# A change to a kernel

A Trainium2 kernel in raw Bass. Each change is traced through the code before it is run; then its result is given, and at the end why.

## The inputs

From the reference program:

~~~python
D_MODEL = 1024
BATCH = 1
SEQ = 512
DEPTH = 2
CHUNK = 64
N_META = 16
N_EVEN = (DEPTH + 1) // 2
N_ODD = DEPTH // 2
EPS = 1e-6
D_FF = 4 * D_MODEL
HG_HEADS = 4
HG_K = 128
HG_V = (D_MODEL // 2) // HG_HEADS
HG_KW = HG_HEADS * HG_K
HG_VW = HG_HEADS * HG_V
MLA_HEADS = 4
NOPE = 128
ROPE = 64
V_DIM = (D_MODEL // 2) // MLA_HEADS
QK_DIM = NOPE + ROPE
Q_RANK = 256
KV_RANK = 256
ROPE_THETA = 10000.0
Q_BLOCK = 128
IN_SPLITS = (HG_KW, 2 * HG_KW, 2 * HG_KW + HG_VW, 2 * HG_KW + 2 * HG_VW,
             2 * HG_KW + 2 * HG_VW + Q_RANK, 2 * HG_KW + 2 * HG_VW + Q_RANK + KV_RANK)
IN_COLS = 2 * HG_KW + 2 * HG_VW + Q_RANK + KV_RANK + ROPE
POOL_WINDOWS = (2, 4, 8, 16)
POOL_GROUPS = len(POOL_WINDOWS)
POOL_G = D_MODEL // POOL_GROUPS
DEPTH_2 = 1
N_MEM = 256
N_MIXERS = 3
MIXER_W = D_MODEL
GDN_DK = 128
GDN_DV = 128
GDN_HEADS = MIXER_W // GDN_DV
GDN_KW = GDN_HEADS * GDN_DK
GDN_VW = GDN_HEADS * GDN_DV
GDN_QKV = 2 * GDN_KW + GDN_VW
CONV_K = 4
ML_DQK = 64
def setup_inputs(seed=0):
    out = dict(first_inputs(seed))
    for name, value in second_inputs(seed + 1).items():
        if name != "x":
            out[name + "_2"] = value
    return out
def setup_inputs(seed=0):
    import zlib
    import numpy as np
    out = dict(_drawn_inputs(seed))
    spreads = {}
    factors = {'mlp_norm': 2.962,
     'hgrn_out_norm': 21.592,
     'mla_q_a_norm': 8.0,
     'mla_kv_a_norm': 8.0,
     'q_norm': 8.0,
     'k_norm': 8.0,
     'mem_norm_2': 26.268,
     'norm_pre_mix_2': 2.854,
     'norm_post_mix_2': 27.687,
     'norm_pre_ffn_2': 17.197,
     'norm_post_ffn_2': 37.112,
     'gdn_out_norm_2': 54.472,
     'pool_scale': 3.38}
    for name, (base, spread) in spreads.items():
        noise = np.random.default_rng([zlib.crc32(name.encode()), seed]).standard_normal(out[name].shape)
        drawn = base * np.exp(spread * noise) if base else spread * noise
        out[name] = __import__('jax').numpy.asarray(drawn.astype(out[name].dtype))
    for name, factor in factors.items():
        out[name] = (out[name] * factor).astype(out[name].dtype)
    return out
~~~

## The kernel

This version passes the check below. Parts that the changes do not touch are left out, as marked.

~~~python
import math
from contextlib import ExitStack
import concourse.bass as bass
import numpy as np
from concourse import mybir
F32 = mybir.dt.float32
LNEXP = "natural_log_exp_and_others"
FR = mybir.dt.float32r
U32 = mybir.dt.uint32
ALU = mybir.AluOpType
ACT = mybir.ActivationFunctionType
AXX = mybir.AxisListType.X
P = 128
D = 1024
KT = D // P
META = 16
SEQ = 512
L = META + SEQ
# ... lines 19 to 22 left out
NOPE, ROPE, RANK = 128, 64, 256
QK = NOPE + ROPE
# ... lines 25 to 27 left out
LEVELS = 7
MT = 4 * META
UNITS = HEADS * NCH
NMEM = 256
# ... lines 32 to 34 left out
FREE = 1
# ... lines 36 to 38 left out
VEC = {}
# ... lines 40 to 43 left out
    VEC[_n] = _at
    _at += _w
NVEC = _at
# ... lines 47 to 55 left out
BLOCK0, TILE0 = {}, {}
# ... lines 57 to 72 left out
ADDS = [7, 7, 6, 7, 6, 6, 0, 6]
SUMS = [1, 1, 1, 1, 1, 1, KT, 1]
# ... lines 75 to 82 left out
def build(nc, xT, memT, W, vecs_d, masks_d, rope_d, gates_d, out):
    ctx = ExitStack()
    with ctx:
# ... lines 86 to 108 left out
        H = place("H", [P, KT, L], F32)
# ... lines 110 to 113 left out
        R = [place(f"R{c}", [P, L], F32) for c in range(2)]
        SQ = [place(f"SQ{c}", [P, L], F32) for c in range(2)]
        R2 = place("R2", [P, L], F32)
        L2R = [R[1], R2]
        vecs = place("vecs", [P, NVEC], F32)
        masks = place("masks", [P, LEVELS + 5, P], F32)
        zero = place("zero", [P, 1], F32)
        eps = place("eps", [P, 1], F32)
# ... lines 122 to 125 left out
        ones = masks[:, LEVELS + 2, :]
# ... lines 127 to 159 left out
        RL, SB, TD = [RL0, RL1], [SB0, SB1], [SB0, SB1]
# ... lines 161 to 181 left out
        def total(m):
            return total_a if m < 5 else total_b
# ... lines 184 to 208 left out
        FH, FL, FO, GA0, GA1, GS0, GS1, GC0, GC1 = region(
            S0, ("FH", [P, 11, L], FR), ("FL", [P, 11, L], FR), ("FO", [P, KT, L], F32), ("GA0", [P, L], F32),
            ("GA1", [P, L], F32), ("GS0", [P, L], F32), ("GS1", [P, L], F32), ("GC0", [P, L], F32), ("GC1", [P, L], F32))
        GA, GS, GC = [GA0, GA1], [GS0, GS1], [GC0, GC1]
        ps = ctx.enter_context(nc.psum_tensor("ps", [P, 8, 512], F32))
# ... lines 214 to 218 left out
        tile_done = sem("tile_done")
        evac = [sem(f"evac{c}") for c in range(2)]
        consts_in, vecs_in, rope_in = sem("consts_in"), sem("vecs_in"), sem("rope_in")
        x_in = [sem(f"x_in{c}") for c in range(4)]
        zero_set = sem("zero_set")
        h_final, sq_done, sq_added = sem("h_final"), sem("sq_done"), sem("sq_added")
        sq_summed, r_ready = sem("sq_summed"), sem("r_ready")
        uh_done, u_done, r2_done = sem("uh_done"), sem("u_done"), sem("r2_done")
        relu2_done, hh_done, hid_done = sem("relu2_done"), sem("hh_done"), sem("hid_done")
        out_done = sem("out_done")
        passed = sem("passed")
        X = {n: sem("hg_" + n) for n in ("silu", "f", "d", "k", "lt", "lth", "ltl", "D", "E", "dk", "eb", "EQ", "A", "am", "vt",
                                         "vtc", "kd", "qb", "kt", "ktc", "st", "S", "o", "osq", "on", "or", "og", "oh",
                                         "end")}
        MX = {n: sem("meta_" + n) for n in ("pe", "act", "dve")}
        M = {n: sem("mla_" + n) for n in ("qa", "ksq", "kx", "kturn", "ks", "rope", "sq", "sum", "cn", "chi", "r", "c", "q", "qsum",
                                          "rr", "x", "turn", "s", "sc", "max", "exp", "p", "t", "tc", "pv", "o", "oh",
                                          "end")}
        N = {n: sem(n) for n in ("mem_sq", "mem_sum", "mem_r", "mem_hi", "mem_lo", "mem_vt", "mem_vtc", "dd",
                                 "conv", "conv_silu", "ab", "ab_row", "ab_in", "ab_hi", "ab_lo", "ab_x", "ab_ln", "ab_g", "ab_exp",
                                 "l2_sq", "l2_sum", "l2_r", "l2_done", "ma_s", "ma_o",
                                 "ma_end", "om_hi", "om_lo", "y_t", "f_silu", "f_hh",
                                 "f_hid", "y_out")}
        G = {n: sem("gd_" + n) for n in ("clear", "gb", "dec", "kk", "w", "inv", "vt", "vtc", "kt", "kg", "kq", "pt",
                                         "base", "a", "ac", "p", "up", "ks", "r", "qs", "qc", "y", "yc", "kv", "st",
# ... lines 244 to 248 left out
            v = (ap if len(ap.shape) == 2 else ap).rearrange("p (b s m) -> p b s m", s=2, m=m)
            return v[:, :, 0, :], v[:, :, 1, :]
        def evacuated(t):
            return evac[t % 2], t // 2 + 1 + FREE
        from_one = [N["conv_silu"]] + evac
        block = ctx.enter_context(nc.Block())
        @block.sync
        def _(sp):
            sp.dma_start(H[:, 0:2, :], xT[:, 0:2, :]).then_inc(x_in[0], 16)
            sp.dma_start(vecs[:, :], vecs_d).then_inc(vecs_in, 16)
# ... lines 259 to 267 stand in the diff
                sp.wait_ge(*ready)
                sp.dma_start(raw[s % NB][:, :, :], W[s]).then_inc(raw_in[s % NB], 16)
            def refills(first, last):
                with sp.Fori(first // NB, last // NB) as i:
                    for c in range(NB):
                        sp.wait_ge(w_lo, NB * i + c - NB + 1)
                        sp.dma_start(raw[c][:, :, :], W[bass.ds(NB * i + c, 1), :, :, :].rearrange("a p s e -> p (a s) e")
                                     ).then_inc(raw_in[c], 16)
            gin, end = BLOCK0["gin"] // SLOT + NB, BLOCK0["wout2"] // SLOT + NB
            refills(NB, gin // NB * NB)
            for s in range(gin // NB * NB, gin):
                refill(s, w_lo, s - NB + 1)
            sp.wait_ge(h_final, 16)
            sp.dma_start(spill, H[:, :, META:L]).then_inc(x_in[0], 16)
            for s in range(gin, end):
                refill(s, tile_done, TILE0["gin"] + s - gin + 1)
            sp.wait_ge(G["o"], 8)
            sp.dma_start(H[:, :, META:L], spill).then_inc(x_in[1], 16)
            full = -(-end // NB) * NB
# ... lines 287 to 296 stand in the diff
            pool.memset(eps[:, :], EPS).then_inc(zero_set, 1)
            pool.wait_ge(zero_set, 2)
            pool.wait_ge(N["ab_in"], 16)
            pool.tensor_tensor(ABH[:, :, :], ABW[:, :, :], zero[:, 0:1].rearrange("p (a b) -> p a b", a=1
                               ).to_broadcast([P, KT, 16]), ALU.add).then_inc(N["ab_hi"], 1)
            pool.wait_ge(N["ab_hi"], 1)
            pool.tensor_tensor(ABL[:, :, :], ABW[:, :, :], ABH[:, :, :].bitcast(F32), ALU.subtract
                               ).then_inc(N["ab_lo"], 1)
            for y in range(2 * HEADS):
                pool.wait_ge(M["q"], y + 1)
                a = SQ[y % 2][0:ROPE, :]
                pool.tensor_tensor(a, a, (SR[y % 2] if y < HEADS else KSQ)[:, :], ALU.add).then_inc(M["qa"], 1)
            pool.wait_ge(N["conv"], 24)
            pool.wait_ge(N["conv_silu"], 24 + FREE)
# ... lines 311 to 313 left out
            pool.wait_ge(tile_done, TILE0["wout2"])
# ... lines 315 to 319 left out
            for e in range(KT):
                pool.wait_ge(N["y_t"], e + 1)
                he = H[:, e, META:L]
                pool.tensor_tensor(he, he, GT[e % 2][:, META:L], ALU.add).then_inc(h_final, 1)
        @block.tensor
        def _(pe):
            class Stream:
                pos, tile, slots, tiles = 0, 0, 0, 0
            st = Stream()
            def take():
                s, b = st.pos // SLOT, st.pos % SLOT
                if b == 0:
                    pe.wait_ge(w_lo, s + 1 + st.slots)
                st.pos += 1
                gin = BLOCK0["gin"] <= st.pos - 1 < BLOCK0["wout2"]
                return whi[s % NB][:, b, :], (rlo if gin else wlo)[s % NB][:, b, :]
            def passes(dst, wh, wl, xh, xl, start, stop_):
                for n, (a, b) in enumerate(((wh, xh), (wh, xl), (wl, xh))):
                    mm = pe.matmul(dst, a, b, start=start and n == 0, stop=stop_ and n == 2)
                return mm
            def loop(n, blocks, tiles, body):
                assert blocks % (NB * SLOT) == 0 and tiles % 2 == 0
                pos, tile = st.pos, st.tile
# ... lines 343 to 348 left out
            def tile(ks, n, xh, xl, m=P, before=None, mid=None):
                t = st.tile
                pe.wait_ge(evac[t % 2], t // 2 + FREE + st.tiles // 2)
                dst = psum(t, n, m)
                for k in range(ks):
                    if before:
                        before(k)
                    wh, wl = take()
                    if n == L:
                        a, b = tok(xh(k), n), tok(xl(k), n)
                        for h in range(2):
                            mm = passes(dst[:, h, :], wh[:, 0:m], wl[:, 0:m], a[:, h, :], b[:, h, :], k == 0,
                                        k == ks - 1)
                    else:
                        mm = passes(dst, wh[:, 0:m], wl[:, 0:m], tok(xh(k), n), tok(xl(k), n), k == 0, k == ks - 1)
                    if mid and k == ks // 2 - 1:
                        mid()
                mm.then_inc(tile_done, 1)
                st.tile += 1
            def split_input(m):
                return lambda k: pe.wait_ge(u_done, 8 * (m - (m > 5)) + k + 1)
            def norm_sum(m):
                def ones_product(x, start, stop):
                    if m >= 3:
                        return pe.matmul(ps[:, 4, :], ones, x[:, META:L], start=start, stop=stop)
                    for h in range(2):
                        mm = pe.matmul(ps[:, 4 + h, 0:HALF], ones, x[:, h * HALF:(h + 1) * HALF], start=start, stop=stop)
                    return mm
                pe.wait_ge(sq_added, sum(ADDS[:m + 1]))
                mm = ones_product(total(m), True, ADDS[m] == KT - 1)
                if ADDS[m] < KT - 1:
                    pe.wait_ge(sq_done, KT * (m + 1))
                    mm = ones_product(SQ[1], False, True)
                mm.then_inc(sq_summed, 1)
            def norm_part(m, k):
                pe.wait_ge(sq_done, KT * m + k + 1)
                pe.matmul(ps[:, 4, :], ones, SQ[k % 2][:, META:L], start=k == 0, stop=k == KT - 1
                          ).then_inc(sq_summed, 1)
            def u(k):
                return UH[:, k, :]
            def ul(k):
                return UL[:, k, :]
            def mlp(m, n, layer):
                def quarter(q, first=False):
                    for j in range(8):
                        tile(KT, n, u, ul, before=split_input(m - 1) if j == 0 else None)
                    for e in range(8):
# ... lines 396 to 398 left out
                        tile(8, n, lambda f: HH[:, f, :], lambda f: HL[:, f, :], before=hid_wait)
# ... lines 400 to 416 left out
            def hgrn_decays(h, half):
                pe.wait_ge(X["ltl"], h + 1)
                if half:
                    pe.wait_ge(X["E"], LEVELS * h + 4)
                elif h:
                    pe.wait_ge(X["E"], LEVELS * h)
# ... lines 423 to 426 left out
                mm.then_inc(X["D"], 1)
            def hgrn_sums(h):
# ... lines 429 to 432 left out
                mm.then_inc(X["D"], 1)
            def hgrn_scores(h, l):
# ... lines 435 to 437 left out
                else:
                    pe.wait_ge(X["EQ"], LEVELS * h + l)
# ... lines 440 to 459 left out
            def hgrn_states(h):
# ... lines 461 to 463 left out
                mm.then_inc(X["st"], 1)
# ... lines 465 to 477 left out
            def hgrn_norm(h):
                pe.wait_ge(X["osq"], h + 1)
                pe.wait_ge(X["S"], h + 1)
                pe.matmul(ps[:, 6, :], ones, ZH[:, 12 + h, META:L], start=True, stop=True).then_inc(X["on"], 1)
# ... lines 482 to 509 left out
            def meta_norm():
                pe.wait_ge(MX["act"], 5)
                pe.matmul(ps[:, 7, MT:2 * MT], ones, MSQR[:, :], start=True, stop=True).then_inc(MX["pe"], 1)
            def hgrn():
# ... lines 514 to 517 left out
                for h in range(HEADS):
# ... lines 519 to 551 left out
                        hgrn_keys_turned(0)
                    else:
                        hgrn_states(h)
                    if h + 1 < HEADS:
                        hgrn_decays(h + 1, 0)
                    if h == 0:
                        meta_outputs()
                    hgrn_scores(h, 7)
                    if h == 0:
# ... lines 561 to 571 stand in the diff
                if k % 2 == 0:
                    wh, wl = take()
                c = ROPE * (k % 2)
                for h in range(2):
                    mm = passes(psum(t, L, ROPE)[:, h, :], wh[:, c:c + ROPE], wl[:, c:c + ROPE],
                                tok(u(k), L)[:, h, :], tok(ul(k), L)[:, h, :], k == 0, k == KT - 1)
            mm.then_inc(tile_done, 1)
            st.tile += 1
            def z_tile(x, mid=None):
                assert st.tile == FT["z%d" % x]
                tile(KT, L, u, ul, mid=mid)
            def csum(x):
                pe.wait_ge(M["sq"], x + 1)
                for g in range(2):
                    mm = pe.matmul(ps[:, 4 + 2 * (x // 2) + g, 0:HALF], ones, SQ[x % 2][:, g * HALF:(g + 1) * HALF],
                                   start=x % 2 == 0, stop=x % 2 == 1)
                mm.then_inc(M["sum"], 1)
# ... lines 589 to 603 left out
            for h in range(HEADS):
                tile(2, L, lambda k: CHI[:, k, :], lambda k: CLO[:, k, :])
                t = st.tile
                pe.wait_ge(evac[t % 2], t // 2 + FREE)
                wh, wl = take()
# ... lines 609 to 613 left out
                mm.then_inc(tile_done, 1)
# ... lines 615 to 648 left out
            for c in range(NCH):
                t, (q0, n, _) = st.tile, span(c)
                pe.wait_ge(evac[t % 2], t // 2 + FREE)
# ... lines 652 to 655 left out
                mm.then_inc(tile_done, 1)
# ... lines 657 to 747 left out
            pe.wait_ge(*evacuated(TILE0["memkv"] + 6))
            pe.wait_ge(*evacuated(TILE0["memkv"] + 7))
# ... lines 750 to 767 left out
            def gate_sums():
                pe.wait_ge(N["ab_g"], 1)
                pe.matmul(ps[:, 7, 128:160], upper, AB[:, 0, :], start=True, stop=True)
                pe.matmul(ps[:, 7, 160:192], ones, AB[:, 0, :], start=True, stop=True).then_inc(N["ab"], 1)
# ... lines 772 to 781 left out
            def head_norm(y, bank):
# ... lines 783 to 793 left out
                pe.matmul(ps[:, bank, :], ones, SQ[y % 2][:, META:L], start=True, stop=True).then_inc(N["l2_sum"], 1)
# ... lines 795 to 817 left out
            def values_turned(j):
                c, g = j // 2, j % 2
                if j == 0:
                    pe.wait_ge(N["conv_silu"], 24 + FREE)
# ... lines 822 to 824 left out
            def between(j):
                def hook(k):
                    if (j, k) == (1, 0):
                        gate_sums()
                    if (j, k) == (9, 4):
                        head_norm(0, 4)
                        head_norm(1, 5)
                    if (j, k) == (10, 2):
                        head_norm(2, 6)
                        head_norm(3, 7)
                    if (j, k) == (12, 0):
                        decay(0)
                        decay(1)
                    if (j, k) == (12, 6):
                        decay(2)
                        decay(3)
                    if (j, k) == (15, 2):
                        head_norm(4, 4)
                        head_norm(5, 5)
                    if (j, k) == (16, 0):
                        head_norm(6, 6)
                        head_norm(7, 7)
                    if (j, k) == (18, 0):
                        decay(4)
                        decay(5)
                    if (j, k) == (18, 6):
                        decay(6)
                        decay(7)
                    if (j, k) == (19, 4):
                        keys(0)
                        keys(1)
                    if (j, k) == (20, 2):
                        keys(2)
                        keys(3)
                    if (j, k) == (21, 2):
                        keys(4)
                        keys(5)
                    if (j, k) == (22, 2):
                        keys(6)
                        keys(7)
                    if 25 <= j < 29 and k == 0:
                        head_norm(8 + 2 * (j - 25), 4)
                        head_norm(9 + 2 * (j - 25), 5)
                    if 28 <= j and k == 4:
                        values_turned(j - 28)
                return hook
# ... lines 871 to 962 left out
            def state_keys(c, g):
                pe.wait_ge(G["st"], 2 * (c - 1) + g + 1)
# ... lines 965 to 1029 left out
                        pe.wait_ge(G["lo"], 8)
                return hook
            for e in range(KT):
                tile(12, SEQ, lambda k: OMH[:, k, :] if k < HEADS else YH[:, k - HEADS, :],
                     lambda k: OML[:, k, :] if k < HEADS else YL[:, k - HEADS, :], before=mixed(e))
            norm_sum(5)
            def first_input(k):
                norm_part(6, k)
                split_input(6)(k)
# ... lines 1039 to 1050 stand in the diff
                if ready:
                    act.wait_ge(*ready)
                if ADDS[m]:
                    if k >= 3:
                        act.wait_ge(sq_added, sum(ADDS[:m]) + k - 2)
                elif k >= 2:
                    act.wait_ge(sq_summed, sum(SUMS[:m]) + k - 1)
                dst = SQ[k % 2] if k or not ADDS[m] else total(m)
                c = META if m >= 3 else 0
                act.activation(dst[:, c:L], src[:, c:L], ACT.Square).then_inc(sq_done, 1)
            def rstd(m, n=D):
                act.wait_ge(sq_summed, sum(SUMS[:m + 1]))
                r = R[m % 2]
                if m >= 3:
                    r = r[:, META:L]
                    act.activation(r, ps[:, 4, :], ACT.Ln, bias=eps[:, 0:1], scale=1.0 / n)
                else:
                    r = r[:, :]
                    act.activation(tok(r, L), ps[:, 4:6, 0:HALF], ACT.Ln, bias=eps[:, 0:1], scale=1.0 / n)
                act.drain()
                act.activation(r, r, ACT.Exp, scale=-0.5).then_inc(r_ready, 1)
            def hi(m, k, vec):
                g = vecs[:, VEC[vec] + k:VEC[vec] + k + 1]
                c = META if m >= 3 else 0
                act.activation(UH[:, k, c:L], H[:, k, c:L], ACT.Copy, scale=g).then_inc(uh_done, 1)
            class Head:
                slot = 0
            def weights_hi(t, tiles=0, slots=0, to=None):
                to = to or min(END_OF[t] // SLOT + NB, NSLOTS)
                while Head.slot < to:
                    s = Head.slot
                    act.wait_ge(raw_in[s % NB], slots * (16 // NB) + 16 * (s // NB + 1))
                    if s >= NB:
                        act.wait_ge(tile_done, last_tile(s - NB) + 1 + tiles)
                    act.activation(whi[s % NB][:, :, :], raw[s % NB][:, :, :], ACT.Copy).then_inc(w_hi, 1)
                    Head.slot += 1
            act.preload_act_table_set(LNEXP)
            act.wait_ge(vecs_in, 16)
            act.wait_ge(zero_set, 2)
            for k in range(KT):
                if k % 2 == 0:
                    act.wait_ge(x_in[k // 2], 16)
                hi(0, k, "mix0")
# ... lines 1094 to 1102 stand in the diff
            def c_square(x):
                if x >= 2:
                    act.wait_ge(M["sum"], x - 1)
                act.wait_ge(*evacuated(FT["c%d" % x]))
                act.activation(SQ[x % 2][:, :], CZ[:, x, :], ACT.Square).then_inc(M["sq"], 1)
            def c_rstd(x):
                r = (R2, R[1])[x]
                act.wait_ge(M["sum"], 2 * x + 2)
                act.activation(tok(r[:, :], L), ps[:, 4 + 2 * x:6 + 2 * x, 0:HALF], ACT.Ln, bias=eps[:, 0:1],
                               scale=1.0 / RANK)
                act.drain()
                act.activation(r[:, :], r[:, :], ACT.Exp, scale=-0.5).then_inc(M["r"], 1)
            def c_hi(x):
                act.wait_ge(M["cn"], x + 1)
                act.activation(CHI[:, x, :], CZ[:, x, :], ACT.Copy).then_inc(M["chi"], 1)
# ... lines 1118 to 1125 left out
            act.activation(KSQ[:, :], KR[:, :], ACT.Square).then_inc(M["ksq"], 1)
# ... lines 1127 to 1134 left out
            def head_square(y):
                if y >= 2:
                    act.wait_ge(M["qsum"], y - 1)
                if y < HEADS:
                    act.wait_ge(*evacuated(FT["qn%d" % y]))
                    act.wait_ge(*evacuated(FT["qr%d" % y]))
                    act.activation(SR[y % 2][:, :], QR[:, y, :], ACT.Square)
# ... lines 1142 to 1144 left out
                act.activation(SQ[y % 2][:, :], a, ACT.Square).then_inc(M["q"], 1)
            def head_rstd(y):
# ... lines 1147 to 1153 left out
                act.activation(a, a, ACT.Exp, scale=-0.5).then_inc(M["rr"], 1)
                if y + 2 < 2 * HEADS:
                    head_square(y + 2)
            def values_out(c):
                t, n = FT["vt%d" % c], META if c == 0 else P
                act.wait_ge(tile_done, t + 1)
                act.activation(VT[0:n, c, :], psum(t, SEQ, n), ACT.Copy).then_inc(evac[t % 2], 1)
# ... lines 1161 to 1181 left out
            def exps(x):
# ... lines 1183 to 1187 left out
                act.activation(PP[x % 2][0:n, 0:nk], flat[0:n, 2048:2048 + nk], ACT.Exp, bias=stat[0:n, j:j + 1],
                               scale=QK ** -0.5, accum_out=stat[0:n, 8 + j:9 + j]).then_inc(M["exp"], 1)
# ... lines 1190 to 1200 left out
            def output(x):
# ... lines 1202 to 1204 left out
                act.activation(QN[:, h, q0:q0 + n], flat[:, 3584:3584 + n], ACT.Copy).then_inc(M["o"], 1)
            def hgrn_log(h):
# ... lines 1207 to 1214 left out
                act.activation(T1[:, :], T1[:, :], ACT.Ln, bias=1.0).then_inc(X["f"], 1)
            def hgrn_key(h):
                act.wait_ge(X["d"], h + 1)
                act.activation(ZH[:, 8 + h, :], ZH[:, 8 + h, :], ACT.Exp).then_inc(X["k"], 1)
            exps(0)
            for x in range(HEADS * NCH):
# ... lines 1221 to 1233 left out
                if x == 5:
                    act.drain()
                    g = VEC["hg_out"]
                    act.activation(ZH[:, 4:8, :], ZH[:, 4:8, :], ACT.Copy, scale=vecs[:, g:g + 1]).then_inc(X["silu"], 1)
# ... lines 1238 to 1241 left out
                if x == 16:
                    act.dma_start(MR[:, :, :], masks_d[:, LEVELS + 5:LEVELS + 15, :]).then_inc(x_in[2], 16)
# ... lines 1244 to 1246 left out
            def hgrn_log_hi(h):
                act.wait_ge(X["lt"], h + 1)
                act.activation(LTH[h % 2][:, :, :].rearrange("p c v -> p (c v)"), ps[:, 7, :], ACT.Copy).then_inc(X["lth"], 1)
            def hgrn_exp(h, l):
                act.wait_ge(X["D"], 3 * h + (1 if l <= 4 else 2))
# ... lines 1252 to 1256 left out
            def hgrn_exp_keys(h):
                act.wait_ge(X["D"], 3 * h + 2)
                act.activation(ED[:, :].rearrange("p (c t) -> p c t", c=4), ps[:, 0:4, 3 * P:4 * P], ACT.Exp
                               ).then_inc(X["dk"], 1)
            def hgrn_exp_sums(h):
                act.wait_ge(X["D"], 3 * h + 3)
                act.activation(GL[:, 0:4], ps[:, 6, P - 1:4 * P:P], ACT.Exp)
                act.activation(QB[h % 2][:, :], ps[:, 6, :], ACT.Exp).then_inc(X["eb"], 1)
            def hgrn_values_out(h):
                act.wait_ge(X["vt"], h + 1)
                act.activation(VTT[h % 2][:, :, :].rearrange("p c v -> p (c v)"), ps[:, 6, :], ACT.Copy).then_inc(X["vtc"], 1)
            def hgrn_keys_out(h):
                act.wait_ge(X["kt"], h + 1)
                act.activation(KDT[:, :, :].rearrange("p c v -> p (c v)"), ps[:, 6, 0:3 * P], ACT.Copy).then_inc(X["ktc"], 1)
            def hgrn_square(h):
                act.wait_ge(X["o"], h + 1)
                act.activation(ZH[:, 12 + h, META:L], ps[:, 7, :], ACT.Square).then_inc(X["osq"], 1)
            def hgrn_rstd(h):
# ... lines 1275 to 1278 left out
                act.activation(a, a, ACT.Exp, scale=-0.5).then_inc(X["or"], 1)
            def hgrn_hi(h):
                act.wait_ge(X["og"], h + 1)
                act.activation(UH[:, h, META:L], ZH[:, 12 + h, META:L], ACT.Copy).then_inc(X["oh"], 1)
            def mla_hi(h):
                act.activation(UH[:, 4 + h, :], QN[:, h, :], ACT.Copy).then_inc(M["oh"], 1)
# ... lines 1285 to 1289 left out
            act.activation(LMH[:, :], ps[0:MT, 6, 0:P], ACT.Copy).then_inc(MX["act"], 1)
# ... lines 1291 to 1294 left out
            act.activation(XM[:, :, :].rearrange("p l t -> p (l t)"), ps[:, 6, 0:5 * MT], ACT.Exp).then_inc(MX["act"], 1)
# ... lines 1296 to 1299 left out
            for h in range(HEADS):
                hgrn_exp_keys(h)
                if h == 1:
# ... lines 1303 to 1305 left out
                    act.activation(MSQR[:, :], MSQR[:, :], ACT.Exp, scale=-0.5).then_inc(MX["act"], 1)
# ... lines 1307 to 1312 left out
                else:
                    meta_done(4)
                    act.activation(KDTZ[:, :, :].rearrange("p h k -> p (h k)"), ps[0:MT, 6, :], ACT.Copy).then_inc(MX["act"], 1)
# ... lines 1316 to 1323 left out
                else:
                    meta_done(5)
                    act.activation(SM[:, :, :].rearrange("p h k -> p (h k)"), ps[:, 6, :], ACT.Copy).then_inc(MX["act"], 1)
# ... lines 1327 to 1335 left out
                if h == 0:
                    meta_done(6)
                    act.activation(MSQR[:, :], ps[:, 7, 0:MT], ACT.Square).then_inc(MX["act"], 1)
# ... lines 1339 to 1345 left out
            for t in (6, 7):
                act.wait_ge(*evacuated(TILE0["wout"] + t))
            for e in range(KT):
                hi(1, e, "mlp0")
            def mlp(layer, n, m):
                odd = TILE0["mlp%d" % layer] % 2
                b = TILE0["mlp%d" % layer]
                def quarter(i, last, first=False):
                    q, base = i + FQ * layer, i * 16 + b
                    for j in range(8):
                        act.wait_ge(tile_done, base + j + 1)
# ... lines 1357 to 1359 left out
                        act.activation(r, psum(odd + j, n), ACT.Relu).then_inc(evac[(odd + j) % 2], 1)
                        act.wait_ge(evac[(odd + j) % 2], i * 8 + (b + j) // 2 + 1 + FREE)
                        act.activation(tok(HH[:, j, :], n), r, ACT.Square).then_inc(hh_done, 1)
# ... lines 1363 to 1408 left out
            act.activation(VMT[:, :, :], ps[:, 6:8, :], ACT.Copy).then_inc(N["mem_vtc"], 1)
# ... lines 1410 to 1416 left out
            act.activation(AB[:, 3:5, :], AB[:, 3:5, :], ACT.Ln, bias=1.0).then_inc(N["ab_ln"], 1)
# ... lines 1418 to 1422 left out
            def head_square(y):
# ... lines 1424 to 1428 left out
                act.activation(SQ[y % 2][:, META:L], QKV[:, x, :], ACT.Square).then_inc(N["l2_sq"], 1)
            def head_rstd(y, bank, to):
# ... lines 1431 to 1434 left out
                act.activation(a, a, ACT.Exp, scale=-0.5).then_inc(N["l2_r"], 1)
# ... lines 1436 to 1443 left out
            def decay(j):
# ... lines 1445 to 1447 left out
                for x in range(4):
                    n = 4 * j + x
                    last = act.activation(PTD[:, n, :], ps[:, 6 + j % 2, x * P:(x + 1) * P], ACT.Exp,
                                          bias=SCAL[:, 3, n:n + 1])
# ... lines 1452 to 1459 left out
            act.activation(SCAL[:, 5, :], ps[:, 7, 160:192], ACT.Exp).then_inc(N["ab_exp"], 1)
# ... lines 1461 to 1511 left out
            def exps(h):
# ... lines 1513 to 1515 left out
                for c in range(4):
                    last = act.activation(am_p[h % 2][:, c, :],
                                          ps[:, 2 * (h % 2) + c // 2, NMEM * (c % 2):NMEM * (c % 2 + 1)], ACT.Exp,
                                          bias=am_s[h % 2][:, c:c + 1], scale=P ** -0.5,
                                          accum_out=am_s[h % 2][:, 4 + c:5 + c])
                last.then_inc(M["exp"], 1)
            def shares_out(h):
                act.wait_ge(M["t"], UNITS + h + 1)
                act.activation(am_t[:, :, :], ps[:, 6:8, :], ACT.Copy).then_inc(M["tc"], 1)
            def memory_out(h):
                act.wait_ge(N["ma_o"], h + 1)
                act.activation(ZQ[:, 8 + h, :], ps[:, 4, :], ACT.Copy).then_inc(N["ma_end"], 1)
            def keys_out(j, bank):
                c, g = j // 2, j % 2
                act.wait_ge(G["kt"], j + 1)
                for x in range(4):
                    n = 4 * j + x
                    last = act.activation(KG[c][:, 4 * g + x, :], ps[:, bank, x * P:(x + 1) * P], ACT.Copy,
                                          scale=SCAL[:, 4, n:n + 1])
# ... lines 1535 to 1550 left out
            def memory_hi(h):
                act.activation(OMH[:, h, :], ZQ[:, 8 + h, :], ACT.Copy).then_inc(N["om_hi"], 1)
            def corner32(c):
# ... lines 1554 to 1557 left out
                act.activation(A32[p][96:P, :, 64:96], ps[96:P, b, :].rearrange("p (h t) -> p h t", h=GH)[:, :, 32:64],
                               ACT.Copy).then_inc(G["ac"], 1)
# ... lines 1560 to 1592 left out
            def queries_out(c, g):
                act.wait_ge(G["qs"], 2 * (c - 1) + g + 1)
                act.wait_ge(G["on"], 2 * (c - 1) + g + 1)
                for x in range(4):
                    n = 8 * c + 4 * g + x
                    last = act.activation(QS[g][:, x, :], ps[:, 5 + 2 * g, x * P:(x + 1) * P], ACT.Copy,
                                          scale=SCAL[:, 2, n:n + 1])
                last.then_inc(G["qc"], 1)
            def solved(c, g):
                act.wait_ge(G["y"], 2 * c + g + 1)
                act.activation(YT[g][:, :, :], by_head(4 + 2 * g), ACT.Copy).then_inc(G["yc"], 1)
            def rstd_heads(c, g):
# ... lines 1605 to 1611 left out
                act.activation(a, a, ACT.Exp, scale=-0.5).then_inc(G["nr"], 1)
            def gated_hi(c, g):
                act.wait_ge(G["gt"], 2 * c + g + 1)
                act.activation(YH[:, 4 * g:4 * g + 4, c * P:(c + 1) * P], YG[g][:, :, :], ACT.Copy).then_inc(G["hi"], 1)
# ... lines 1616 to 1639 left out
            for e in range(KT):
                t = TILE0["wout2"] + e
                act.wait_ge(tile_done, t + 1)
                act.activation(tok(Y[:, e, :], SEQ), psum(t, SEQ), ACT.Copy).then_inc(evac[t % 2], 1)
                weights_hi(t)
                act.drain()
                square(5, e, Y[:, e, :])
            rstd(5)
            for e in range(KT):
                square(6, e, H[:, e, :], (h_final, 16 + e + 1))
                hi(6, e, "pre_ffn")
            rstd(6)
            act.preload_act_table(ACT.Silu)
            def f_hi(a, j):
                act.wait_ge(*evacuated(TILE0["ffn"] + 30 * a + 2 * j + 1))
                act.activation(FH[:, j, META:L], GC[j % 2][:, META:L], ACT.Copy).then_inc(N["f_hh"], 1)
            for a in range(2):
                for j in range(11):
                    act.wait_ge(*evacuated(TILE0["ffn"] + 30 * a + 2 * j))
                    act.activation(GS[j % 2][:, META:L], GA[j % 2][:, META:L], ACT.Silu).then_inc(N["f_silu"], 1)
                    weights_hi(TILE0["ffn"] + 30 * a + 2 * j)
                    if j:
                        f_hi(a, j - 1)
                    weights_hi(TILE0["ffn"] + 30 * a + 2 * j + 1)
# ... lines 1664 to 1673 stand in the diff
                dve.sem_inc(first, FREE)
            def lo(m, k, vec):
                g = vecs[:, VEC[vec] + k:VEC[vec] + k + 1]
                dve.wait_ge(uh_done, 8 * (m - (m > 5)) + k + 1)
                c = META if m >= 3 else 0
                dve.scalar_tensor_tensor(UL[:, k, c:L], H[:, k, c:L], g, UH[:, k, c:L].bitcast(F32), ALU.mult,
                                         ALU.subtract).then_inc(u_done, 1)
            def added(m, k):
                if k:
                    dve.wait_ge(sq_done, KT * m + k + 1)
                    c = META if m >= 3 else 0
                    dve.drain()
                    dve.tensor_tensor(total(m)[:, c:L], total(m)[:, c:L], SQ[k % 2][:, c:L], ALU.add
                                      ).then_inc(sq_added, 1)
            def scaled(t, n, dst, r, extra=0, m=P):
                dve.wait_ge(tile_done, t + 1 + extra)
                dve.tensor_tensor(dst, psum(t, n, m), tok(r[0:m, :], n), ALU.mult).then_inc(evac[t % 2], 1)
# ... lines 1691 to 1696 left out
                    dve.wait_ge(w_hi, s + 1 + slots)
                    gin = isinstance(slots, int) and BLOCK0["gin"] <= (s + slots) * SLOT < BLOCK0["wout2"]
                    dve.tensor_tensor((rlo if gin else wlo)[s % NB][:, :, :], raw[s % NB][:, :, :], whi[s % NB][:, :, :].bitcast(F32),
                                      ALU.subtract).then_inc(w_lo, 1)
                    Rest.slot += 1
            dve.wait_ge(vecs_in, 16)
            for k in range(KT):
                if k % 2 == 0:
                    dve.wait_ge(x_in[k // 2], 16)
# ... lines 1706 to 1714 stand in the diff
            def gain(n, x=0):
                return vecs[:, VEC[n] + x:VEC[n] + x + 1]
            def z_out(x):
                t = FT["z%d" % x]
                scaled(t, L, tok(ZH[:, x, :], L), R[0])
                weights_lo(t)
            def c_norm(x):
                dve.scalar_tensor_tensor(CZ[:, x, :], CZ[:, x, :], gain("cq", x), (R2 if x < 2 else R[1])[:, :], ALU.mult,
                                         ALU.mult).then_inc(M["cn"], 1)
# ... lines 1724 to 1727 left out
            for x in range(4):
                scaled(FT["c%d" % x], L, tok(CZ[:, x, :], L), R[0])
                weights_lo(FT["c%d" % x])
            scaled(FT["kr"], L, tok(KR[:, :], L), R[0], m=ROPE)
# ... lines 1732 to 1759 left out
            def plain(name, dst, m=P):
                t = FT[name]
                dve.wait_ge(tile_done, t + 1)
                dve.tensor_copy(tok(dst, L), psum(t, L, m)).then_inc(evac[t % 2], 1)
# ... lines 1764 to 1839 left out
            def hgrn_weigh(h, l):
                m = CH >> l
                dve.wait_ge(X["E"], LEVELS * h + l)
# ... lines 1843 to 1858 left out
            def hgrn_state(h):
                dve.wait_ge(X["st"], h + 1)
# ... lines 1861 to 1983 left out
            def mlp(layer, n, m, split):
# ... lines 1985 to 1990 left out
                def quarter(i, last, early=False):
# ... lines 1992 to 2005 left out
                    for e in range(8):
                        dve.wait_ge(tile_done, base + 8 + e + 1)
                        a, he = tok(TD[e % 2][:, :], n), tok(H[:, e, :], n)
# ... lines 2009 to 2066 left out
            for e in range(KT):
                t, g = TILE0["pool"] + e, VEC["pool"] + e
                dve.wait_ge(tile_done, t + 1)
                he = tok(H[:, e, :], SEQ)
# ... lines 2071 to 2114 left out
            for j in range(24):
                t, c = TILE0["gin"] + j, GIN_ORDER[j]
                dve.wait_ge(tile_done, t + 1)
                xp, ca = XP[j % 2], CA[j % 2]
                dve.tensor_tensor(xp[:, 3:3 + SEQ], psum(t, SEQ), R[0][:, META:L], ALU.mult).then_inc(evac[t % 2], 1)
                gin_lo(j)
                dve.drain()
                if j >= 2:
                    dve.wait_ge(N["conv_silu"], j - 1 + FREE)
# ... lines 2124 to 2132 left out
                if j == 1:
# ... lines 2134 to 2138 left out
                    dve.tensor_tensor(SCAL[:, 4, :], ps[:, 7, 160:192], SCAL[:, 3, :], ALU.add).then_inc(N["ab_x"], 1)
# ... lines 2140 to 2167 left out
            for x in range(12):
                t = TILE0["gin"] + 24 + x
                dve.wait_ge(tile_done, t + 1)
                dve.tensor_tensor(ZQ[:, x, :], psum(t, SEQ), R[0][:, META:L], ALU.mult).then_inc(evac[t % 2], 1)
# ... lines 2172 to 2261 left out
            def state(c, g):
# ... lines 2263 to 2270 left out
                last.then_inc(G["st"], 1)
            def output(c, g):
                dve.wait_ge(G["o"], 2 * c + g + 1)
                a = QS[g][:, :, :]
                if c:
                    dve.tensor_tensor(a, a, by_head(5 + 2 * g), ALU.add).then_inc(G["oo"], 1)
# ... lines 2277 to 2325 left out
            for e in range(KT):
                weights_lo(TILE0["wout2"] + e)
                if e:
                    added(5, e - 1)
            dve.wait_ge(r_ready, 6)
            for e in range(KT):
                g = VEC["post_mix"] + e
                if e >= 2:
                    dve.wait_ge(h_final, 16 + e - 1)
                dve.scalar_tensor_tensor(GT[e % 2][:, META:L], Y[:, e, META:L], vecs[:, g:g + 1], R[1][:, META:L],
# ... lines 2336 to 2340 left out
            dve.wait_ge(r_ready, 7)
            def f_lo(a, j):
                dve.wait_ge(N["f_hh"], 11 * a + j + 1)
                dve.tensor_tensor(FL[:, j, META:L], GC[j % 2][:, META:L], FH[:, j, META:L].bitcast(F32), ALU.subtract
                                  ).then_inc(N["f_hid"], 1)
            for a in range(2):
                b = TILE0["ffn"] + 30 * a
                for j in range(11):
                    if j >= 2:
                        dve.wait_ge(N["f_silu"], 11 * a + j - 1)
                    dve.wait_ge(tile_done, b + 2 * j + 1)
                    dve.tensor_tensor(GA[j % 2][:, META:L], psum(b, SEQ), R[0][:, META:L], ALU.mult
                                      ).then_inc(evac[b % 2], 1)
                    weights_lo(b + 2 * j)
                    if j:
                        f_lo(a, j - 1)
                    dve.wait_ge(tile_done, b + 2 * j + 2)
                    dve.wait_ge(N["f_silu"], 11 * a + j + 1)
                    dve.drain()
                    dve.tensor_tensor(GC[j % 2][:, META:L], psum(b + 1, SEQ), GS[j % 2][:, META:L], ALU.mult
# ... lines 2361 to 2367 stand in the diff
                        dve.tensor_tensor(FO[:, e, META:L], psum(t, SEQ), R[0][:, META:L], ALU.mult
                                          ).then_inc(evac[t % 2], 1)
                        weights_lo(t)
                    else:
                        x = GA[e % 2][:, META:L]
                        dve.drain()
                        dve.tensor_tensor(x, psum(t, SEQ), R[0][:, META:L], ALU.mult).then_inc(evac[t % 2], 1)
                        weights_lo(t)
                        dve.drain()
# ... lines 2377 to 2390 stand in the diff
    masks = []
    for l in range(1, LEVELS + 1):
        m = CH >> l
        masks.append((s // (2 * m) == t // (2 * m)) & (s % (2 * m) < m) & (t % (2 * m) >= m))
    half = ROPE // 2
    turn = np.where(t == s - half, -1.0, 0.0) * (s < ROPE) + np.where(t == s + half, 1.0, 0.0) * (t < ROPE)
    early = np.where((s == 0) & (t >= 64), BIG, 0.0)
    masks += [s == t, s <= t, s >= 0, turn + early, np.where(s > t, BIG, 0.0)]
    for l in range(1, LEVELS + 1):
        m = CH >> l
        block, right = s // m == t // m, t % (2 * m) >= m
        masks.append(block & np.where(right, s <= t, s > t))
    masks += [s > t, s <= t, (s // META == t // META) & (s > t)]
    return np.ascontiguousarray(np.stack([np.broadcast_to(x, (P, P)) for x in masks], 1).astype(np.float32))
# ... lines 2405 to 2410 left out
def pack(i):
    blocks = []
    def put(w, cols, kt=None):
        w = np.asarray(w)
        for c in cols:
            for k in range(w.shape[0] // P) if kt is None else kt:
                b = np.zeros((P, P), np.float32)
                part = w[k * P:(k + 1) * P, c:c + P]
                b[:, 0:part.shape[1]] = part
# ... lines 2420 to 2508 left out
~~~

## The check

Each version is built for the chip and then run in the instruction-level simulator with its race detector on. The run must end, and the outputs must be finite and agree with the reference within bounds. A version can fail by a data race, a semaphore race, a deadlock, NaN or inf, wrong values, a read of memory that it has not written, or a refusal by the build. The simulator fills memory that was never written with NaN and refuses most reads of bytes that still belong to an earlier tile.

## Change 1, to the kernel above

~~~diff
--- before.py
+++ after.py
@@ -259,9 +259,10 @@
             sp.dma_start(raw[0][:, :, :], W[0]).then_inc(raw_in[0], 16)
             for c in range(1, 4):
                 sp.dma_start(H[:, 2 * c:2 * c + 2, :], xT[:, 2 * c:2 * c + 2, :]).then_inc(x_in[c], 16)
-            sp.dma_start(masks[:, :, :], masks_d[:, 0:LEVELS + 5, :]).then_inc(consts_in, 16)
             for c in range(1, NB):
                 sp.dma_start(raw[c][:, :, :], W[c]).then_inc(raw_in[c], 16)
+                if c == 1:
+                    sp.dma_start(masks[:, :, :], masks_d[:, 0:LEVELS + 5, :]).then_inc(consts_in, 16)
             sp.dma_start(TAB[:, :, :], rope_d).then_inc(rope_in, 16)
             sp.dma_start(ABW[:, :, :], gates_d).then_inc(N["ab_in"], 16)
             def refill(s, *ready):
@@ -287,10 +288,12 @@
             for s in range(end, full):
                 refill(s, w_lo, s - NB + 1)
             refills(full, NSLOTS)
-            for k in range(KT):
-                sp.wait_ge(N["y_out"], k + 1)
-                sp.dma_start(out[:, k, :], H[:, k, META:L]).then_inc(out_done, 16)
-            sp.wait_ge(out_done, 16 * KT)
+            for x in range(2):
+                for y, (e, n) in enumerate(((0, 4), (4, 2), (6, 2))):
+                    sp.wait_ge(N["y_out"], 3 * x + y + 1)
+                    sp.dma_start(out[:, e:e + n, x * NMEM:(x + 1) * NMEM],
+                                 H[:, e:e + n, META + x * NMEM:META + (x + 1) * NMEM]).then_inc(out_done, 16)
+            sp.wait_ge(out_done, 16 * 6)
         @block.gpsimd
         def _(pool):
             pool.memset(zero[:, :], 0.0).then_inc(zero_set, 1)
@@ -561,11 +564,11 @@
                         hgrn_states(0)
                 hgrn_outputs(HEADS - 1)
                 hgrn_norm(HEADS - 1)
-            pe.wait_ge(consts_in, 16)
+            def first_norm():
+                pe.wait_ge(consts_in, 16)
+                norm_sum(0)
             for x in range(4):
-                tile(KT, L, u, ul, before=split_input(0) if x == 0 else None)
-                if x == 0:
-                    norm_sum(0)
+                tile(KT, L, u, ul, before=split_input(0) if x == 0 else None, mid=first_norm if x == 1 else None)
             t = st.tile
             pe.wait_ge(evac[t % 2], t // 2 + FREE)
             for k in range(KT):
@@ -1039,12 +1042,31 @@
             for a in range(2):
                 for j in range(22):
                     tile(KT, SEQ, u, ul, before=first_input if a == j == 0 else None)
-                for e in range(KT):
+                for e in range(KT if a == 0 else KT - 2):
                     def hid_wait(f):
                         if e == 0:
                             pe.wait_ge(N["f_hid"], 11 * a + f + 1)
                     tile(11, SEQ, lambda f: FH[:, f, :], lambda f: FL[:, f, :], before=hid_wait)
-            norm_sum(7)
+            def last_norm(x):
+                c = META + x * NMEM
+                pe.wait_ge(sq_added, sum(ADDS) - 1 + x)
+                pe.matmul(ps[:, 4 + x, 0:NMEM], ones, total(7)[:, c:c + NMEM], start=True, stop=False)
+                pe.wait_ge(sq_done, KT * 8 - 2 + 2 * x + 2)
+                pe.matmul(ps[:, 4 + x, 0:NMEM], ones, SQ[1][:, c:c + NMEM], start=False, stop=True).then_inc(sq_summed, 1)
+            pos, t = st.pos, st.tile
+            for x in range(2):
+                st.pos = pos
+                for e in range(2):
+                    pe.wait_ge(evac[(t + e) % 2], (t + e) // 2 + FREE)
+                    c = META + x * NMEM
+                    for f in range(11):
+                        wh, wl = take()
+                        mm = passes(ps[:, 2 * ((t + e) % 2) + x, 0:NMEM], wh, wl, FH[:, f, c:c + NMEM], FL[:, f, c:c + NMEM],
+                                    f == 0, f == 10)
+                        if x == 1 and e == 0 and f == 5:
+                            last_norm(0)
+                    mm.then_inc(tile_done, 1)
+            last_norm(1)
         @block.scalar
         def _(act):
             def square(m, k, src, ready=None):
@@ -1094,9 +1116,8 @@
                 if k == 1:
                     weights_hi(0, to=1)
             square(0, 0, H[:, 0, :])
-            square(0, 1, H[:, 1, :])
             weights_hi(0, to=2)
-            for k in range(2, KT):
+            for k in range(1, KT):
                 square(0, k, H[:, k, :])
             weights_hi(0, to=NB)
             rstd(0)
@@ -1664,10 +1685,24 @@
                 f_hi(a, 10)
                 for e in range(KT):
                     weights_hi(TILE0["ffn"] + 30 * a + 22 + e)
-                    if a:
+                    if a and e < KT - 2:
                         square(7, e, FO[:, e, :], (h_final, 24 + e + 1))
+                        act.drain()
+                        act.activation(FO[:, e, META:L], FO[:, e, META:L], ACT.Copy,
+                                       scale=vecs[:, VEC["post_ffn"] + e:VEC["post_ffn"] + e + 1]).then_inc(N["f_hh"], 1)
             act.preload_act_table_set(LNEXP)
-            rstd(7)
+            for x in range(2):
+                c = META + x * NMEM
+                r = R[1][:, c:c + NMEM]
+                for e in range(KT - 2, KT):
+                    act.wait_ge(h_final, 24 + KT - 2 + 2 * x + e - KT + 2 + 1)
+                    if x == 0:
+                        act.wait_ge(sq_added, sum(ADDS[:7]) + e - 2)
+                    act.activation(SQ[e % 2][:, c:c + NMEM], FO[:, e, c:c + NMEM], ACT.Square).then_inc(sq_done, 1)
+                act.wait_ge(sq_summed, sum(SUMS[:7]) + x + 1)
+                act.activation(r, ps[:, 4 + x, 0:NMEM], ACT.Ln, bias=eps[:, 0:1], scale=1.0 / D)
+                act.drain()
+                act.activation(r, r, ACT.Exp, scale=-0.5).then_inc(r_ready, 1)
         @block.vector
         def _(dve):
             for first in from_one:
@@ -1706,9 +1741,8 @@
                 lo(0, k, "mix0")
                 if k == 1:
                     weights_lo(0, to=1)
-            added(0, 1)
             weights_lo(0, to=2)
-            for k in range(2, KT):
+            for k in range(1, KT):
                 added(0, k)
             weights_lo(0, to=NB)
             dve.wait_ge(r_ready, 1)
@@ -2361,7 +2395,7 @@
                                       ).then_inc(evac[(b + 1) % 2], 1)
                     weights_lo(b + 2 * j + 1)
                 f_lo(a, 10)
-                for e in range(KT):
+                for e in range(KT if a == 0 else KT - 2):
                     t = b + 22 + e
                     dve.wait_ge(tile_done, t + 1)
                     if a == 0:
@@ -2377,14 +2411,54 @@
                         dve.tensor_tensor(FO[:, e, META:L], FO[:, e, META:L], x, ALU.add).then_inc(h_final, 1)
                         if e:
                             added(7, e - 1)
-            dve.wait_ge(r_ready, 8)
-            for e in range(KT):
-                g = VEC["post_ffn"] + e
-                x, he = GA[e % 2][:, META:L], H[:, e, META:L]
+            t = TILE0["ffn"] + 58
+            def part(x):
+                return slice(META + x * NMEM, META + (x + 1) * NMEM)
+            def evict_half(x, e):
+                a = GA[e][:, part(x)]
+                dve.wait_ge(tile_done, t + 2 * x + e + 1)
                 dve.drain()
-                dve.scalar_tensor_tensor(x, FO[:, e, META:L], vecs[:, g:g + 1], R[1][:, META:L], ALU.mult, ALU.mult)
+                dve.tensor_tensor(a, ps[:, 2 * ((t + e) % 2) + x, 0:NMEM], R[0][:, part(x)], ALU.mult)
                 dve.drain()
-                dve.tensor_tensor(he, he, x, ALU.add).then_inc(N["y_out"], 1)
+                o = FO[:, KT - 2 + e, part(x)]
+                dve.tensor_tensor(o, o, a, ALU.add).then_inc(h_final, 1)
+            def add_half(x):
+                dve.wait_ge(sq_done, KT * 7 + KT - 2 + 2 * x + 1)
+                a = total(7)[:, part(x)]
+                dve.drain()
+                dve.tensor_tensor(a, a, SQ[0][:, part(x)], ALU.add).then_inc(sq_added, 1)
+            def scale_tiles(x, e, n):
+                o = FO[:, e:e + n, part(x)]
+                dve.tensor_tensor(o, o, R[1][:, part(x)].rearrange("p (a t) -> p a t", a=1).to_broadcast([P, n, NMEM]), ALU.mult)
+            def scale_tile(x, e):
+                o, g = FO[:, e, part(x)], VEC["post_ffn"] + e
+                dve.scalar_tensor_tensor(o, o, vecs[:, g:g + 1], R[1][:, part(x)], ALU.mult, ALU.mult)
+            def add_tiles(x, e, n):
+                h = H[:, e:e + n, part(x)]
+                dve.tensor_tensor(h, h, FO[:, e:e + n, part(x)], ALU.add).then_inc(N["y_out"], 1)
+            def finish(x, between=None):
+                dve.wait_ge(r_ready, 8 + x)
+                dve.wait_ge(N["f_hh"], 22 + KT - 2)
+                scale_tiles(x, 0, 4)
+                scale_tiles(x, 4, 2)
+                if between:
+                    between()
+                scale_tile(x, 6)
+                scale_tile(x, 7)
+                dve.drain()
+                add_tiles(x, 0, 4)
+                add_tiles(x, 4, 2)
+                add_tiles(x, 6, 2)
+            evict_half(0, 0)
+            added(7, 5)
+            evict_half(0, 1)
+            add_half(0)
+            def sixth():
+                evict_half(1, 0)
+                add_half(1)
+            finish(0, sixth)
+            evict_half(1, 1)
+            finish(1)
 def constants():
     s = np.arange(P)[:, None]
     t = np.arange(P)[None, :]
~~~

### Trace

1. The diff, hunk by hunk.
- sync start: the `masks` load moves behind `raw[1]`; `consts_in` is unchanged.
- sync tail: six half-column stores wait on `y_out` 1..6; `out_done` ends at 96.
- tensor start: `consts_in` and `norm_sum(0)` move into the middle of tile 1 (banks 4, 5).
- tensor end: in the second FFN pass, six whole tiles, then tiles 6 and 7 in two column halves of 256. `st.pos` is rewound. `last_norm(x)` uses bank 4+x, `sq_added`, `sq_done`, `sq_summed`.
- scalar start: `square(0, 1)` follows `weights_hi(0, to=2)`.
- scalar end: FO tiles 0..5 are scaled by gain with `f_hh`; half squares and half rstd follow.
- vector start: `added(0, 1)` follows `weights_lo(0, to=2)`.
- vector end: `evict_half`, `add_half`, `finish`; they touch FO, GA, H, `total(7)`, `h_final`, `sq_added`, `y_out`.

2. Start of the kernel. Does any queue wait in a circle? ACT waits `raw_in[1]`, which SP issues without a wait. DVE's `weights_lo(0, to=2)` needs `w_hi` 2, issued by ACT before square 1. `added(0, k)` needs `sq_done` k+1. For k=3 `square` waits `sq_added` 1, given by `added(0, 1)`. Nothing circular there.

3. `first_norm` runs at k == 3 of tile 1. Tile 1 waits `evac[1]` at FREE, set by `dve.sem_inc(first, FREE)`, so it does not need R[0]. Tile 2 needs tile 0 evacuated, hence R[0], hence the norm, which is now issued earlier in PE's order than tile 2. The first 12 weight blocks must be in the first NB slots; NB and SLOT are in lines left out. Norm banks are 4 and 5, while tiles use banks 0..3 (`2*((t+e)%2)+x` gives the layout). No conflict in the printed lines.

4. `h_final` in the tail. After tiles 0..5 it is 30. Half evictions give 31, 32 (x=0) and 33, 34 (x=1). ACT waits `24 + 6 + 2x + e - 6 + 1`: 31, 32, 33, 34. These agree.

5. `sq_done`. Seven norms of 8 give 56, tiles 0..5 give 62, halves give 63, 64, 65, 66. `add_half(x)` waits 56+6+2x+1 = 63 and 65, the e=6 squares. `last_norm` waits 64-2+2x+2 = 64 and 66, the e=7 squares. Both agree.

6. `sq_added`. ADDS is 7, 7, 6, 7, 6, 6, 0, 6, with sum 45; before norm 7 it is 39. In the vector loop, e now runs 0..5, so `added(7, e-1)` runs for k=0..4. k=0 does nothing, and k=1..4 bring 40..43. `added(7, 5)` brings 44. `add_half(0)` brings 45, `add_half(1)` 46.
The ACT waits `sum(ADDS[:7]) + e - 2` are 43 for e=6 (tile 4 consumed from SQ[0]) and 44 for e=7 (tile 5 consumed from SQ[1]); this confirms the numbering.

7. What does `last_norm` wait for? `pe.wait_ge(sq_added, sum(ADDS) - 1 + x)` is 44 for x=0 and 45 for x=1. The value 44 means tile 5 is added, not the first half of tile 6. The next line reads `total(7)[:, c:c + NMEM]`, columns 16..271. `add_half(0)` reads and writes exactly these columns and only then raises 45. For x=1 the wait of 45 is met by `add_half(0)`, while `add_half(1)` writes columns 272..527 before 46. Both waits are one short.

8. Does another wait on PE close it? The last_norm(0) call sits after f=5 of x=1, e=0. The preceding waits are `evac[(t+e)%2]` at `(t+e)//2 + FREE`, the same values as for x=0, so they pass at once and refer to tiles two back. `take()` waits only on `w_lo`. The wait for `sq_done` 64 stands after the matmul that reads `total(7)`, and it is raised by ACT, whose e=7 square waits `h_final` 32 and `sq_added` 44. On DVE, `evict_half(0, 1)` gives 32 before `add_half(0)` in program order, so even this wait would not cover the add. No printed edge leads from `add_half(0)` to the matmul, nor from the matmul back to the write. The engines synchronise only through semaphores, as the Trainium skill's architecture overview says.

9. For x=1: the PE matmul on the second half has passed `sq_added` 45. `add_half(1)` waits `sq_done` 65, which needs ACT to have passed `h_final` 33, by `evict_half(1, 0)`. PE's position after tile x=1, e=1 says nothing about DVE having finished this add. The same unordered pair recurs.

10. PSUM in the tail. x=0 of tile t uses bank 2*(t%2), x=1 the next bank. DVE evicts the x=0 bank while PE writes the x=1 bank. `last_norm(0)` writes bank 4 and ACT reads it after `sq_summed` 15; bank 5 is separate. Each group is one start/stop chain in its own bank. The skill's PSUM page speaks of collisions per bank and quadrant, and none arises here.

11. Remaining tail. `r_ready` 8 and 9 match the two half rstds. `sq_summed` waits are 14+1 and 14+2. `f_hh` ends at 22+6 = 28, matching `finish`. ACT's in-place gain follows a drain and its own square. Tiles 6 and 7 get gain through `scale_tile`. `y_out` rises three times per half, as SP expects. DVE drains before `add_tiles`. `finish(0, sixth)` needs PE tile t+3, which PE reaches after last_norm(0) without needing `finish`; no cycle.

12. Weight rewind: `st.pos = pos` reuses 22 blocks. Whether these all still sit in NB slots, and whether `weights_lo` has loaded them by tile 57, depends on NB, SLOT and END_OF in lines left out. It stays open and is not counted.

13. Weighing. The shared accumulator `total(7)` is read by PE under a count satisfied before DVE's last add into the same columns. This lack of order exists on every schedule, so a race detector should report it, even where timing would leave the numbers right. Other counts close. The forecast is a data race on `total(7)` between the ones matmul and `add_half`.

Verdict before the run: it fails with a data race (chance of passing: 4 in 100).

### Result

The version failed with a data race.

~~~text
RaceCondition: Single-core race (core 0)
WRITE(total_b_165) without proper synchronization with prior op READ(total_b_165) which is PE instruction #10355, but this WRITE is only synchronized with PE instructions through #10336.
Prior Instruction I-10970 :  PE Matmult wait:S[sq_added]>=44 out=[dt.float32@ps_set+2048:[[4096, 128], [1, 256]]] in=[dt.float32@total_b_165_set+16:[[528, 128], [1, 256]], dt.float32@masks_74_set+1152:[[1536, 128], [1, 128]]] start_tensor_calc=True stop_tensor_calc=False tile_size=(128, 128) tile_position=(0, 0) 
Current Instruction I-16632 : DVE TensorTensor out=[dt.float32@total_b_165_set+16:[[528, 128], [1, 256]]] in=[dt.float32@total_b_165_set+16:[[528, 128], [1, 256]], dt.float32@SQ0_70_set+16:[[528, 128], [1, 256]]] op=AluOpType.add  update:S[sq_added]++1
~~~

## Trying a fix

Step 7 found this fault. The message's PE Matmult with `S[sq_added]>=44` is `last_norm(0)` reading `total_b` from column 16; the DVE TensorTensor adding `SQ0` is `add_half(0)`. The repair must supply counts 45 and 46, the latter mending `last_norm(1)` too.

~~~diff
--- before.py
+++ after.py
@@ -1050,5 +1050,5 @@
             def last_norm(x):
                 c = META + x * NMEM
-                pe.wait_ge(sq_added, sum(ADDS) - 1 + x)
+                pe.wait_ge(sq_added, sum(ADDS) + x)
                 pe.matmul(ps[:, 4 + x, 0:NMEM], ones, total(7)[:, c:c + NMEM], start=True, stop=False)
                 pe.wait_ge(sq_done, KT * 8 - 2 + 2 * x + 2)
~~~

With 45 and 46 each ones matmul follows the add into its own columns. No circle arises: `add_half(0)` needs only the two x=0 half tiles, and `add_half(1)` needs half tile t+3 and `r_ready` 8, which `last_norm(0)` lets through. The remaining risk is a fault hidden behind this one, chiefly the rewound 22 blocks, which must still lie in the weight slots; `NB` and `SLOT` are left out. Chance of passing: 88 in 100.

The patched version passed the check.

The run confirms that waits of 45 and 46 close the reported pair and leave no other failure in the simulator; the patched version was not run on a chip. The patch cures the fault: each read of `total(7)` now follows the last add into its half. It gives up only the unsafe overlap of that matmul with `add_half`. The half tiles and the rewind of `st.pos` stay, though no run tested any hunk alone.

## Why change 1 failed

The deciding rule is in the skill's architecture overview: the engines run in parallel and order only through semaphores, so a reader's count must include the last add into what it reads. Before the change, `norm_sum(7)` waited for `sum(ADDS[:m + 1])`, which then included every add.

A chip could give wrong values: a matmul that runs before the add misses tile 6's squares in that half, so the rstd is wrong (not run).

The trace in hindsight. Steps 6 and 7 decided it by counting `sq_added`, and step 8 rightly found no other PE wait that covers the add. The message names the x=0 pair; the x=1 pair of steps 7 and 9 rests on the same arithmetic, and the patched version mends both waits. Steps 3 and 12 rested on left-out lines (`NB`, `SLOT`, slot residency after the rewind of `st.pos`). The patched version keeps that rewind and passes, which settles the doubt for the simulator only.

To carry over. When a reduction on a shared accumulator is split into halves with hand-written semaphore counts, count every increment up to the last add into each half and compare it with the reader's wait.
